# A change to a kernel

A Trainium2 kernel in Tile. Each change is traced through the code before it is run; then its result is given, and at the end why.

## The inputs

From the reference program:

~~~python
D_MODEL = 1024
BATCH = 1
SEQ = 512
DEPTH = 1
N_META = 16
BLOCK = 128
PAD_FRONT = BLOCK - N_META
WINDOW = 128
HEAD_DIM = 64
N_Q_HEADS = D_MODEL // HEAD_DIM
N_KV_HEADS = max(1, N_Q_HEADS // 8)
GQA_GROUP = N_Q_HEADS // N_KV_HEADS
ATT_WIDTH = N_Q_HEADS * HEAD_DIM
KV_WIDTH = N_KV_HEADS * HEAD_DIM
ROPE_THETA = 10000.0
RWKV_HEAD = 64
RWKV_HEADS = D_MODEL // RWKV_HEAD
RWKV_WIDTH = RWKV_HEADS * RWKV_HEAD
LORA_W = max(32, int(round(1.8 * D_MODEL ** 0.5 / 32)) * 32)
LORA_A = max(32, int(round(1.8 * D_MODEL ** 0.5 / 32)) * 32)
LORA_G = max(32, int(round(0.6 * D_MODEL ** 0.8 / 32)) * 32)
RWKV_COLS = 3 * RWKV_WIDTH + LORA_W + LORA_A + LORA_G
GN_EPS = 64e-5
GATE_COLS = 2 * D_MODEL
IN_COLS = ATT_WIDTH + 2 * KV_WIDTH + RWKV_COLS + GATE_COLS
D_FF = int(round(8 * D_MODEL / 3 / 256)) * 256
RMS_EPS = 1e-6
NEG = -1e30
kernel_name = "hybrid_swa_sink_rwkv7_macaron_meta"
_first_inputs = setup_inputs
~~~

The reference program's inputs, by name, type and shape:

~~~text
x: float32 [1, 512, 1024]
meta_tokens: float32 [16, 1024]
norm_ffn1: float32 [1, 1024]
ffn1_w_in: float32 [1, 1024, 5632]
ffn1_w_out: float32 [1, 2816, 1024]
norm_mix: float32 [1, 1024]
w_in: float32 [1, 1024, 6688]
rwkv_mu: float32 [1, 3360]
sinks: float32 [1, 16]
w0: float32 [1, 1024]
w2: float32 [1, 64, 1024]
a0: float32 [1, 1024]
a2: float32 [1, 64, 1024]
g2: float32 [1, 160, 1024]
k_k: float32 [1, 1024]
k_a: float32 [1, 1024]
r_k: float32 [1, 16, 64]
lnx_w: float32 [1, 1024]
lnx_b: float32 [1, 1024]
w_attn_branch: float32 [1, 1024, 1024]
w_rwkv_branch: float32 [1, 1024, 1024]
w_out: float32 [1, 1024, 1024]
norm_ffn2: float32 [1, 1024]
ffn2_w_in: float32 [1, 1024, 5632]
ffn2_w_out: float32 [1, 2816, 1024]
norm_final: float32 [1024]
~~~

## The kernel

This version passes the check below. Parts that the changes do not touch are left out, as marked.

~~~python
from contextlib import ExitStack
import numpy as np
import concourse.bass as bass
import concourse.tile as tile
from concourse import mybir
from concourse._compat import with_exitstack
F32 = mybir.dt.float32
F32R = mybir.dt.float32r
BF16 = mybir.dt.bfloat16
I32 = mybir.dt.int32
AF = mybir.ActivationFunctionType
OP = mybir.AluOpType
AX = mybir.AxisListType
PSUM = bass.MemoryType.PSUM
P = 128
D = 1024
KD = D // P
NMETA = 16
SEQ = 512
# ... lines 20 to 41 stand in the diff
SCW = 17 + NCH * 65
VEC = {}
_o = 0
for _n, _w in (("g1", 8), ("gm", 8), ("g2", 8), ("gf", 8), ("mul", 3), ("muk", 8), ("mur", 8), ("muv", 8), ("w0", 8),
               ("a0", 8), ("kk", 8), ("ka", 8), ("rk", 8), ("lw", 8), ("lb", 8), ("sink", 8)):
    VEC[_n] = _o
    _o += _w
# ... lines 49 to 56 stand in the diff
def win_cols():
    o = 0
    q0, k0, v0 = 0, 1024, 1152
    r0 = 1280
    rk, rv, wd, ad, gd = r0 + 1024, r0 + 2048, r0 + 3072, r0 + 3136, r0 + 3200
# ... lines 62 to 76 left out
class Ctx:
    pass
@with_exitstack
def hybrid_layer(ctx: ExitStack, tc: tile.TileContext, a, phases="all"):
    nc = tc.nc
    g = Ctx()
    const = ctx.enter_context(tc.tile_pool(name="const", bufs=1))
    wp = ctx.enter_context(tc.tile_pool(name="wp", bufs=3))
    vec = const.tile([P, NV], F32, name="vec")
    con = const.tile([P, NCON], F32, name="con")
    mean = const.tile([P, 1], F32, name="mean")
    nc.gpsimd.memset(mean, 1.0 / D)
    up = ctx.enter_context(tc.tile_pool(name="up", bufs=1))
    def V(n, j=0):
        return vec[:, VEC[n] + j:VEC[n] + j + 1]
    def C(n):
# ... lines 93 to 124 stand in the diff
        return [pt[:, 0, :]], [slice(0, 512)], pt[:, 0, :]
    class Norm:
        def __init__(self, n, gain, tmp, operand=True):
            self.n, self.gain, self.tmp = n, gain, tmp
            if operand:
                self.uh = up.tile([P, KD, NT], F32R, name="uh")
                self.ul = up.tile([P, KD, NT], F32R, name="ul")
            self.rstd = up.tile([P, NT], F32, name="rstd")
            self.operand = operand
        def tile(self, k, h, square=True):
            n = self.n
            if self.operand:
                nc.scalar.activation(out=self.uh[:, k, :n], in_=h, func=AF.Identity, scale=V(self.gain, k))
                nc.vector.scalar_tensor_tensor(out=self.ul[:, k, :n], in0=h, scalar=V(self.gain, k), in1=self.uh[:, k, :n].bitcast(F32),
                                               op0=OP.mult, op1=OP.subtract)
            if square:
                self.square(k, h)
        def square(self, k, h):
# ... lines 143 to 146 left out
            else:
                sq = self.tmp.tile([P, NT], F32, name="rms_sq", tag="t")[:, :n]
# ... lines 149 to 165 left out
    def split(x, hi, lo):
        nc.scalar.copy(out=hi, in_=x)
        nc.vector.tensor_tensor(out=lo, in0=x, in1=hi.bitcast(F32), op=OP.subtract)
    def ffn(h, n, nm, w_in, w_out, gain, squares=None):
        with ExitStack() as es:
            big = es.enter_context(tc.tile_pool(name="ffn", bufs=1))
            tmp = es.enter_context(tc.tile_pool(name="ffn_t", bufs=4))
            ps2 = es.enter_context(tc.tile_pool(name="ffn_ps", bufs=3, space=PSUM))
# ... lines 174 to 178 left out
                pg = ps2.tile([P, 2, 512], F32, name="dn")
                og, cuts, vg = outs_of(pg, n)
                dense(og, w_in[j, :, 0], nm.uh, nm.ul, KD, cuts)
                pu = ps2.tile([P, 2, 512], F32, name="dn")
# ... lines 183 to 199 left out
                po = ps2.tile([P, 2, 512], F32, name="dn")
# ... lines 201 to 209 left out
    def rsqrt(pool, x, n, eps, cap=3e38, tag="n", scale=1.0):
        y = pool.tile([P, 16], F32, name=tag + "y")[:, :n]
        t = pool.tile([P, 16], F32, name=tag + "t")[:, :n]
        if eps:
            xs = pool.tile([P, 16], F32, name=tag + "x")[:, :n]
            nc.vector.tensor_scalar(out=xs, in0=x, scalar1=eps, scalar2=None, op0=OP.add)
            x = xs
        nc.vector.tensor_scalar(out=y.bitcast(I32), in0=x.bitcast(I32), scalar1=-0.5, scalar2=1597463007.0, op0=OP.mult, op1=OP.add)
        for c in (-3.0, -12.0, -768.0):
            nc.vector.tensor_mul(out=t, in0=y, in1=x)
            nc.vector.tensor_mul(out=t, in0=t, in1=y)
            nc.vector.scalar_tensor_tensor(out=y, in0=t, scalar=c, in1=y, op0=OP.add, op1=OP.mult)
        nc.vector.tensor_scalar(out=y, in0=y, scalar1=-scale / 8192, scalar2=cap, op0=OP.mult, op1=OP.min)
        return y
    dram = ctx.enter_context(tc.tile_pool(name="dram", bufs=1, space=bass.MemoryType.DRAM))
# ... lines 225 to 228 left out
    REAL = slice(NMETA, NT)
    ident = C("ident")
    LO, HI = slice(0, 64), slice(64, 128)
    HALVES = [slice(0, HT), slice(HT, NT)]
    FULL = [REAL]
    def mixer(nm):
        uh, ul, rstd = nm.uh, nm.ul, nm.rstd
        es = ctx.enter_context(ExitStack())
        cp = es.enter_context(tc.tile_pool(name="mx_c", bufs=1))
        ring = es.enter_context(tc.tile_pool(name="mx_r", bufs=2))
        tp = es.enter_context(tc.tile_pool(name="mx_t", bufs=1))
        sp = es.enter_context(tc.tile_pool(name="mx_s", bufs=2))
        ap = es.enter_context(tc.tile_pool(name="mx_a", bufs=2))
        ps = es.enter_context(tc.tile_pool(name="mx_ps", bufs=2, space=PSUM))
        dsc = es.enter_context(tc.tile_pool(name="mx_d", bufs=2, space=bass.MemoryType.DRAM))
        def bank(tag):
            return ps.tile([P, 512], F32, name="p" + tag, tag=tag, bufs=BANKS[tag])
# ... lines 246 to 263 stand in the diff
        nc.vector.tensor_scalar(out=omka, in0=vec[:, VEC["ka"]:VEC["ka"] + 8], scalar1=-1.0, scalar2=1.0, op0=OP.mult, op1=OP.add)
# ... lines 265 to 276 stand in the diff
            tm = sp.tile([P, NT + 2], F32, name="tm", bufs=1)
            nc.gpsimd.memset(tm[:M, 0:1], 0.0)
            mu = vec[:M, VEC["mul"] + mu_i:VEC["mul"] + mu_i + 1]
            for c, pt in dense_it(src, HALVES, M):
                if pt is None:
                    yield
                    continue
                nc.vector.tensor_mul(out=o[:M, c], in0=rstd[:M, c], in1=pt)
                nc.scalar.activation(out=tm[:M, c.start + 1:c.stop + 1], in_=o[:M, c], func=AF.Identity, scale=mu)
                nc.vector.scalar_tensor_tensor(out=o[:M, c], in0=o[:M, c], scalar=omm[:M, mu_i:mu_i + 1], in1=tm[:M, c],
# ... lines 287 to 301 stand in the diff
            nc.vector.tensor_mul(out=t4, in0=x1, in1=s)
            nc.gpsimd.tensor_sub(out=t1, in0=t1, in1=t2)
            nc.gpsimd.tensor_add(out=t3, in0=t3, in1=t4)
            return t1, t3
        def qkv():
            rc, rs = T("al"), T("sx")
            nc.sync.dma_start(out=rc, in_=a["rc"])
# ... lines 309 to 333 stand in the diff
                for hf in range(2):
                    for c, pt in dense_it(a["win"][T_Q + 2 * gq + hf], FULL):
                        if pt is None:
                            yield
# ... lines 338 to 381 stand in the diff
                                                           scalar=NEG, op0=OP.add, op1=OP.max, accum_out=mx[:, hp:hp + 1])
                        yield
                    sink = vec[:, VEC["sink"] + 4 * kv:VEC["sink"] + 4 * kv + 4]
                    nm = ap.tile([P, 4], F32, name="nm")
                    sm = ap.tile([P, 4], F32, name="sm")
# ... lines 387 to 391 left out
                    for hp in range(4):
                        nc.scalar.activation(out=st[:, hp, :n], in_=st[:, hp, :n], func=AF.Exp, bias=nm[:, hp:hp + 1],
                                             accum_out=rsum[:, hp:hp + 1])
                    nc.vector.tensor_add(out=rsum, in0=rsum, in1=sm)
                    nc.vector.reciprocal(out=rsum, in_=rsum)
                    for hp in range(4):
# ... lines 398 to 419 stand in the diff
            for i in range(2 * KD):
                for c, pt in dense_it(a["win"][T_G + i], FULL):
# ... lines 422 to 509 stand in the diff
            G.g1 = [ring.tile([P, NCH + 1, P], F32, name="g1e", bufs=RB["g1"]), ring.tile([P, NCH + 1, P], F32, name="g1o", bufs=RB["g1"])]
            G.g2 = ring.tile([P, NCH + 1, CH], F32, name="gg2", bufs=RB["g2"])
            G.gy = [ring.tile([P, NCH, CH], F32, name="gye", bufs=RB["gy"]), ring.tile([P, NCH, CH], F32, name="gyo", bufs=RB["gy"])]
            KBT = ring.tile([P, NCH + 1, P], F32, name="kbt", bufs=1)
# ... lines 514 to 516 left out
            for h, U in ((0, LO), (1, HI)):
                g1 = G.g1[h]
# ... lines 519 to 530 left out
            rkk = E1[:, :SEQ]
# ... lines 532 to 539 left out
            for h, U, Vr in ((0, LO, HI), (1, HI, LO)):
                g1, gy = G.g1[h], G.gy[h]
# ... lines 542 to 560 left out
                nc.sync.dma_start(out=G.Ls[17 * h:17 * h + 9].rearrange("c s t -> s c t"), in_=G.g2[u:u + 32, :, 0:32])
                nc.sync.dma_start(out=G.Ls[17 * h + 9:17 * h + 17].rearrange("c s t -> s c t"), in_=G.g2[u + 32:u + 64, 1:, 32:64])
            for x in late:
                mask(*x)
# ... lines 565 to 572 stand in the diff
            nc.gpsimd.memset(G.W[HI, 0, 0, :], 0.0)
            nc.gpsimd.memset(G.W[LO, 0, 1, :], 0.0)
            for c0, n in ((0, 1), (1, 4), (5, 4)):
                pt = bank("s")
# ... lines 577 to 580 left out
                for i in range(n):
                    c = c0 + i
                    t0, m = (0, NMETA) if c == 0 else (NMETA + CH * (c - 1), CH)
# ... lines 584 to 588 left out
        def stage_i(j, G):
            Xs = dsc.tile([34, 33, 32], F32, name="Xs")
            LT = sp.tile([102, 32, 32], F32, name="LT", bufs=1)
            X = sp.tile([102, 11, 32], F32, name="X", bufs=1)
# ... lines 593 to 599 stand in the diff
                nc.vector.tensor_tensor(out=tmp[:, :n, :w], in0=LT[:, c:c + 1, c + 1:32].to_broadcast([102, n, w]),
                                        in1=X[:, :n, c:c + 1].to_broadcast([102, n, w]), op=OP.mult)
                nc.vector.tensor_add(out=X[:, :n, c + 1:32], in0=X[:, :n, c + 1:32], in1=tmp[:, :n, :w])
                if c % 8 == 7:
# ... lines 604 to 606 left out
            G.xt = ring.tile([P, NCH + 1, CH], F32, name="xt", bufs=RB["xt"])
# ... lines 608 to 615 left out
            yield from pause("inv")
            yield from assemble(G)
        def assemble(G):
            x11 = sp.tile([P, NCH, 32], F32, name="x11", bufs=1)
# ... lines 620 to 633 stand in the diff
                    nc.tensor.matmul(pt[u:u + 32, 32 * c:32 * c + 32], w1[u + 32:u + 64, c, :], G.xt[u + 32:u + 64, c + 1, 32:64],
                                     start=True, stop=True)
                nc.scalar.copy(out=G.xt[u:u + 32, 1:, 32:64], in_=pt[u:u + 32, 0:256].rearrange("p (c x) -> p c x", x=32))
            yield
        def stage_b(j, G):
            py = G.py = bank("y")
            nc.tensor.matmul(py, zb, zb[:, 0:1].to_broadcast([1, 512]), start=True, stop=False)
            W = G.W
# ... lines 642 to 645 left out
            for c in range(NCH + 1):
                pz = bank("c")[:, :CH]
                z = sp.tile([P, CH], F32, name="z")
                for h, U, Vr in heads:
                    K = Vr if c == 0 else slice(0, P)
# ... lines 651 to 665 left out
                if c < NCH:
# ... lines 667 to 669 left out
                    for h, U, Vr in heads:
                        if c == 0:
                            nc.vector.tensor_scalar(out=W[U, 1, h, :], in0=pS[U], scalar1=G.f[U, 0:1], scalar2=None, op0=OP.mult)
                        else:
                            nc.vector.scalar_tensor_tensor(out=W[U, c + 1, h, :], in0=pS[U], scalar=G.f[U, c:c + 1], in1=sf[U],
                                                           op0=OP.mult, op1=OP.add)
                for h, U, Vr in heads:
                    if c > 0:
                        nc.tensor.matmul(yout(c, h), G.gy[h][:, c - 1, :], W[:, c, h, :], start=False, stop=(c >= NCH - 1 and h == 1))
# ... lines 679 to 684 stand in the diff
            s1, s2 = sp.tile([P, 8], F32, name="gs1"), sp.tile([P, 8], F32, name="gs2")
            for q, gr in enumerate(grp):
                nc.scalar.activation(out=ys[:, gr], in_=py[:, gr], func=AF.Copy, accum_out=s1[:, q:q + 1])
            nc.vector.tensor_scalar(out=s1, in0=s1, scalar1=-1.0 / CH, scalar2=None, op0=OP.mult)
# ... lines 689 to 693 left out
            for q, gr in enumerate(grp):
                nc.vector.tensor_scalar(out=yn[:, gr], in0=ys[:, gr], scalar1=s1[:, q:q + 1], scalar2=rv[:, q:q + 1], op0=OP.add,
                                        op1=OP.mult)
            yield
            pt = bank("t")
# ... lines 699 to 705 stand in the diff
            nc.sync.dma_start(out=gb, in_=a["g2b"][:, P * j:P * j + P])
            pt = bank("t")
            nc.tensor.matmul(pt, ga, sg1[:, REAL], start=True, stop=False)
            nc.tensor.matmul(pt, gb, sg2[:, REAL], start=False, stop=True)
# ... lines 710 to 763 stand in the diff
        hp = es.enter_context(tc.tile_pool(name="hp", bufs=1))
        h = hp.tile([P, KD, NT], F32, name="h")
        t0 = es.enter_context(tc.tile_pool(name="t0", bufs=2))
        nm = Norm(NT, "gm" if phases == "mix" else "g1", t0)
        for k in range(KD):
# ... lines 769 to 775 left out
        else:
            for k in range(KD):
                nm.square(k, h[:, k, :])
            with tc.tile_pool(name="mx0", bufs=2, space=PSUM) as p:
# ... lines 780 to 785 left out
    with ExitStack() as es:
        hp = es.enter_context(tc.tile_pool(name="hp3", bufs=1))
        h = hp.tile([P, KD, SEQ], F32, name="h")
        nc.sync.dma_start(out=h, in_=hD[:, :, REAL])
        with ExitStack() as e2:
            bp = e2.enter_context(tc.tile_pool(name="br", bufs=1))
            tp = e2.enter_context(tc.tile_pool(name="br_t", bufs=8))
            ps2 = e2.enter_context(tc.tile_pool(name="br_ps", bufs=4, space=PSUM))
            xh, xl = [], []
            for p in (bp, up, bp):
                xh.append(p.tile([P, KD, NT], F32R, name="uh")[:, :, :SEQ] if p is up else p.tile([P, KD, SEQ], F32R, name="xh%d" % len(xh)))
                xl.append(p.tile([P, KD, NT], F32R, name="ul")[:, :, :SEQ] if p is up else p.tile([P, KD, SEQ], F32R, name="xl%d" % len(xl)))
# ... lines 798 to 806 left out
                    pt = ps2.tile([P, 2, 512], F32, name="dn")
# ... lines 808 to 816 left out
                pt = ps2.tile([P, 2, 512], F32, name="dn")
# ... lines 818 to 833 left out
def constants():
    c = np.zeros((P, NCON), np.float32)
    def put(n, x):
        c[:x.shape[0], CON[n]:CON[n] + x.shape[1]] = x
    put("ident", np.eye(P, dtype=np.float32))
    i = np.arange(P)[:, None] % CH
    jj = np.arange(192)[None, :]
    win = np.where((jj > i) & (jj <= 128 + i), 0.0, 8 * NEG).astype(np.float32)
    z = np.zeros((P, NMETA), np.float32)
# ... lines 843 to 859 stand in the diff
    ang = np.arange(NT, dtype=np.float32)[None, :] * inv[:, None]
    return np.tile(np.cos(ang), (4, 1)).astype(np.float32), np.tile(np.sin(ang), (4, 1)).astype(np.float32)
def prepare(x, meta_tokens, norm_ffn1, ffn1_w_in, ffn1_w_out, norm_mix, w_in, rwkv_mu, sinks, w0, w2, a0, a2, g2, k_k, k_a,
            r_k, lnx_w, lnx_b, w_attn_branch, w_rwkv_branch, w_out, norm_ffn2, ffn2_w_in, ffn2_w_out, norm_final):
# ... lines 864 to 873 left out
    mu = rwkv_mu[0]
    for n, y in (("g1", norm_ffn1), ("gm", norm_mix), ("g2", norm_ffn2), ("gf", norm_final), ("mul", mu[3072:]),
                 ("muk", mu[1024:2048]), ("mur", mu[:1024]), ("muv", mu[2048:3072]), ("w0", w0), ("a0", a0), ("kk", k_k),
                 ("ka", k_a), ("rk", r_k), ("lw", lnx_w), ("lb", lnx_b)):
# ... lines 878 to 884 stand in the diff
        d[f"w{n}in"] = np.ascontiguousarray(np.stack([t[:KF], t[KF:]], 2))
        d[f"w{n}out"] = pack_w(wo[0])
# ... lines 887 to 893 stand in the diff
        d[n] = pack_w(w[0])
    return d
def kernel(**inputs):
    import concourse.bacc as bacc
# ... lines 898 to 909 left out
~~~

## The check

Each version is built for the chip and then run in the instruction-level simulator with its race detector on. The run must end, and the outputs must be finite and agree with the reference within bounds. A version can fail by a data race, a semaphore race, a deadlock, NaN or inf, wrong values, a read of memory that it has not written, or a refusal by the build. The simulator fills memory that was never written with NaN and refuses most reads of bytes that still belong to an earlier tile. Tile gives a tile its slot at its first write; tiles of one tag take their slots in the order in which the code first writes them, while other ready work may be reordered; a deadlock over slots is found when the kernel is built.

## Change 1, to the kernel above

~~~diff
--- before.py
+++ after.py
@@ -20,22 +20,23 @@
 NT = NMETA + SEQ
 HT = NT // 2
 DFF = 2816
+KW = 4
 KF = DFF // P
 NJ = 8
 CH = 64
 NCH = SEQ // CH
 NEG = -1e30
-TBUFS = {"k": 2, "r": 2, "v": 2, "sx": 2, "al": 2}
+TBUFS = {"k": 2, "r": 2, "v": 2, "sx": 2, "al": 2, "E2": 2, "kn": 2}
 BANKS = {"dn": 2, "att": 1, "s": 2, "c": 1, "t": 1, "y": 1}
-STEP = 8
-WBUFS = (3, 2, 2)
-RB = {"g1": 3, "gy": 2, "g2": 2, "W": 2, "kb": 2, "xt": 2, "bv": 2}
+ORDER = "lkdsnrve"
+WBUFS = (3, 4, 4)
+RB = {"g1": 3, "gy": 2, "g2": 2, "W": 2, "kb": 2, "xt": 2}
 COUNTS = []
-PAUSE = {"sq": 1, "rn": 1, "el": 1, "inv": 1, "x11": 1, "w1": 1}
-WEIGHT = {"stage_a1": 1, "stage_p": 1, "stage_i": 1, "stage_b": 1, "stage_t": 1, "att": 1}
-ATT = (-1, 7)
-GATES = {7: 16}
-PRIO = {'stage_b': 200}
+PAUSE = {"sq": 1, "rn": 1, "el": 1, "inv": 1}
+PLAN = {"qkv": (-4, 1), "stage_a1": (-3, 1.03), "stage_p": (-1.89, 1), "stage_i": (-1, 0.946), "stage_b": (-0.145, 0.532),
+        "stage_t": (1, 0.557), "att": (-1.146, 0.897), "gate": (6.897, 0.128)}
+STEPS = {"qkv": 30, "stage_a1": 19, "stage_p": 12, "stage_i": 9, "stage_b": 27, "stage_t": 5, "att": 14, "gate": 2}
+GATE = 0.247
 S_DECAY = float(np.exp(np.float32(-0.5)))
 GN_EPS = 64e-5
 RMS_EPS = 1e-6
@@ -49,8 +50,7 @@
 NV = _o
 CON, CONW = {}, {}
 _o = 0
-for _n, _w in (("ident", 128), ("am", 208), ("bones", 128),
-               ("scan", SCW), ("xinit", 352)):
+for _n, _w in (("ident", 128), ("am", 208), ("bones", 128)):
     CON[_n], CONW[_n] = _o, _w
     _o += _w
 NCON = _o
@@ -93,32 +93,28 @@
         return con[:, CON[n]:CON[n] + CONW[n]]
     def half(ap):
         return ap.rearrange("p (h t) -> p h t", h=2)
-    def load_w(src, K, M=P, eng=None):
-        hi = wp.tile([P, KD, P], F32R, name="whi", bufs=WBUFS[1])
-        lo = wp.tile([P, KD, P], F32R, name="wlo", bufs=WBUFS[2])
-        for k in range(0, K, KD // 2):
-            n = min(KD // 2, K - k)
-            raw = wp.tile([P, KD // 2, P], F32, name="raw", bufs=WBUFS[0])[:, :n, :M]
-            c = slice(k, k + n)
-            nc.sync.dma_start(out=raw, in_=src[:, c, :])
-            nc.scalar.copy(out=hi[:, c, :M], in_=raw)
-            (eng or nc.vector).tensor_tensor(out=lo[:, c, :M], in0=raw, in1=hi[:, c, :M].bitcast(F32), op=OP.subtract)
+    def load_w(src, n, M=P, eng=None):
+        hi = wp.tile([P, KW, P], F32R, name="whi", bufs=WBUFS[1])[:, :n, :M]
+        lo = wp.tile([P, KW, P], F32R, name="wlo", bufs=WBUFS[2])[:, :n, :M]
+        raw = wp.tile([P, KW, P], F32, name="raw", bufs=WBUFS[0])[:, :n, :M]
+        nc.sync.dma_start(out=raw, in_=src)
+        nc.scalar.copy(out=hi, in_=raw)
+        (eng or nc.vector).tensor_tensor(out=lo, in0=raw, in1=hi.bitcast(F32), op=OP.subtract)
         return hi, lo
     ready = []
     def preload(src):
-        ready.append(load_w(src, KD))
+        ready.extend(load_w(src[:, k:k + KW, :], KW) for k in range(0, KD, KW))
+    def products(o, hi, lo, xh, xl, c, k, last):
+        nc.tensor.matmul(o, hi, xh[:, k, c], start=(k == 0), stop=False)
+        nc.tensor.matmul(o, hi, xl[:, k, c], start=False, stop=False)
+        nc.tensor.matmul(o, lo, xh[:, k, c], start=False, stop=last)
     def dense(outs, src, xh, xl, K, cuts, M=P):
-        done = 0
-        while done < K:
-            n = min(KD, K - done)
-            hi, lo = ready.pop() if ready else load_w(src[:, done:done + n, :], n, M)
+        for k0 in range(0, K, KW):
+            n = min(KW, K - k0)
+            hi, lo = ready.pop(0) if ready else load_w(src[:, k0:k0 + n, :], n, M)
             for o, c in zip(outs, cuts):
                 for k in range(n):
-                    kk = done + k
-                    nc.tensor.matmul(o, hi[:, k, :M], xh[:, kk, c], start=(kk == 0), stop=False)
-                    nc.tensor.matmul(o, hi[:, k, :M], xl[:, kk, c], start=False, stop=False)
-                    nc.tensor.matmul(o, lo[:, k, :M], xh[:, kk, c], start=False, stop=(kk == K - 1))
-            done += n
+                    products(o, hi[:, k, :], lo[:, k, :], xh, xl, c, k0 + k, k0 + k == K - 1)
     def outs_of(pt, n):
         if n == NT:
             return [pt[:, 0, :HT], pt[:, 1, :HT]], [slice(0, HT), slice(HT, NT)], pt[:, :, :HT]
@@ -246,18 +242,23 @@
         def T(tag, n=NT):
             return tp.tile([P, SCW], F32, name="t" + tag, bufs=TBUFS.get(tag, 1))[:, :n]
         def dense_it(src, cuts, M=P):
-            hi, lo = load_w(src, KD, M, nc.gpsimd)
+            w = []
             for c in cuts:
                 pt = bank("dn")[:M, :c.stop - c.start]
-                for k in range(KD):
-                    nc.tensor.matmul(pt, hi[:, k, :M], uh[:, k, c], start=(k == 0), stop=False)
-                    nc.tensor.matmul(pt, hi[:, k, :M], ul[:, k, c], start=False, stop=False)
-                    nc.tensor.matmul(pt, lo[:, k, :M], uh[:, k, c], start=False, stop=(k == KD - 1))
-                    if k % STEP == STEP - 1 and k < KD - 1:
+                for q in range(KD // KW):
+                    if len(w) == q:
+                        w.append(load_w(src[:, KW * q:KW * q + KW, :], KW, M, nc.gpsimd))
+                    for k in range(KW):
+                        products(pt, w[q][0][:, k, :], w[q][1][:, k, :], uh, ul, c, KW * q + k, KW * q + k == KD - 1)
+                    if KW * q + KW < KD:
                         yield None, None
                 yield c, pt
         zb = cp.tile([1, P], BF16, name="zb")
         nc.gpsimd.memset(zb, 0.0)
+        keep = cp.tile([P, SCW], BF16, name="keep")
+        nc.gpsimd.memset(keep, 1.0)
+        nc.gpsimd.memset(keep[:, 0:1], 0.0)
+        nc.gpsimd.memset(keep[:, 17:SCW:65], 0.0)
         omm = cp.tile([P, 27], F32, name="omm")
         nc.vector.tensor_scalar(out=omm, in0=vec[:, VEC["mul"]:VEC["mul"] + 27], scalar1=-1.0, scalar2=1.0, op0=OP.mult, op1=OP.add)
         omka = cp.tile([P, 8], F32, name="omka")
@@ -265,12 +266,14 @@
         hw0 = cp.tile([P, 16], F32, name="hw0")
         nc.vector.tensor_scalar(out=hw0, in0=vec[:, VEC["w0"]:VEC["w0"] + 16], scalar1=0.5, scalar2=None, op0=OP.mult)
         ind1 = con[:, CON["bones"]:CON["bones"] + P:CH]
-        lwa = cp.tile([P, NT], F32, name="lwa")
+        xw = cp.tile([P, NT], F32R, name="xw")
+        xa = cp.tile([P, NT], F32R, name="xa")
         sg1 = cp.tile([P, NT], F32, name="sg1")
         sg2 = cp.tile([32, NT], F32, name="sg2")
-        kD = dram.tile([P, NT], F32, name="kD")
-        vD = dram.tile([P, NT], F32, name="vD")
-        qD = dram.tile([NCH, P, 512], F32, name="qD")
+        kD = dram.tile([2, CH, NT], F32, name="kD")
+        vD = dram.tile([NT, P], F32, name="vD")
+        qD = dram.tile([NCH, 2, CH, 512], F32, name="qD")
+        bD = dram.tile([NJ, P, SEQ], F32, name="bD")
         def affine(x, out=None):
             nc.gpsimd.tensor_scalar(out=x if out is None else out, in0=x, scalar1=0.5, scalar2=0.5, op0=OP.mult, op1=OP.add)
         def project(src, mu_i, o, M=P):
@@ -287,15 +290,20 @@
                                                op0=OP.mult, op1=OP.add)
                 yield
         def loras():
+            lwa = T("kn")
             yield from project(a["win"][T_LORA], 0, lwa)
-            nc.scalar.activation(out=lwa[0:64], in_=lwa[0:64], func=AF.Tanh)
+            nc.scalar.activation(out=lwa[LO], in_=lwa[LO], func=AF.Tanh)
+            for x, R, S in ((xw, LO, HI), (xa, HI, LO)):
+                nc.scalar.copy(out=x[R], in_=lwa[R])
+                nc.vector.tensor_tensor(out=x[S], in0=lwa[R], in1=x[R].bitcast(F32), op=OP.subtract)
             yield from project(a["win"][T_LORA + 1], 1, sg1)
             yield from project(a["wgd"], 2, sg2, M=32)
             for t in (sg1, sg2):
                 nc.scalar.activation(out=t, in_=t, func=AF.Tanh, scale=0.5)
                 affine(t)
         def rotate(x1, x2, c, s, rows, n):
-            t1, t2, t3, t4 = (T(q)[:rows, :n] for q in ("yx", "ys", "E2", "gs"))
+            t1, t2 = (T(q)[:rows, :n] for q in ("ys", "gs"))
+            t3, t4 = (ap.tile([P, 512], F32, name="ld")[:rows, :n] for _ in range(2))
             nc.vector.tensor_mul(out=t1, in0=x1, in1=c)
             nc.vector.tensor_mul(out=t2, in0=x2, in1=s)
             nc.vector.tensor_mul(out=t3, in0=x2, in1=c)
@@ -309,25 +317,33 @@
             nc.sync.dma_start(out=rs, in_=a["rs"])
             nc.vector.tensor_mul(out=rc, in0=rc, in1=rstd)
             nc.vector.tensor_mul(out=rs, in0=rs, in1=rstd)
+            vf = T("E2")
             for c, pt in dense_it(a["win"][T_VQ], HALVES):
                 if pt is None:
                     yield
                     continue
-                t = T("gs", HT)
-                nc.vector.tensor_mul(out=t, in0=rstd[:, c], in1=pt)
-                nc.sync.dma_start(out=vD[:, c], in_=t)
+                nc.vector.tensor_mul(out=vf[:, c], in0=rstd[:, c], in1=pt)
+                yield
+            for t0, n in ((0, 4), (512, 1)):
+                m = min(P, NT - t0)
+                pt = bank("att")
+                for q in range(n):
+                    nc.tensor.transpose(out=pt[:m, P * q:P * q + P], in_=vf[:, t0 + P * q:t0 + P * q + m], identity=ident)
+                vt = ap.tile([P, 512], F32, name="ld")
+                nc.scalar.copy(out=vt[:m, :P * n], in_=pt[:m, :P * n])
+                nc.sync.dma_start(out=vD[t0:t0 + m * n].rearrange("(q t) d -> t q d", q=n),
+                                  in_=vt[:m, :P * n].rearrange("t (q d) -> t q d", d=P))
                 yield
             for c, pt in dense_it(a["win"][T_KQ], HALVES):
                 if pt is None:
                     yield
                     continue
-                x1, x2 = T("cs", HT)[0:64], T("sq", HT)[0:64]
+                x1, x2 = T("E2", HT)[0:64], T("E2", HT)[0:64]
                 nc.scalar.copy(out=x1, in_=pt[0:64])
                 nc.scalar.copy(out=x2, in_=pt[64:128])
-                o1, o2 = rotate(x1, x2, rc[0:64, c], rs[0:64, c], 64, HT)
-                for kv in range(2):
-                    nc.sync.dma_start(out=kD[64 * kv:64 * kv + 32, c], in_=o1[32 * kv:32 * kv + 32])
-                    nc.sync.dma_start(out=kD[64 * kv + 32:64 * kv + 64, c], in_=o2[32 * kv:32 * kv + 32])
+                for o, x in enumerate(rotate(x1, x2, rc[0:64, c], rs[0:64, c], 64, HT)):
+                    for kv in range(2):
+                        nc.sync.dma_start(out=kD[kv, 32 * o:32 * o + 32, c], in_=x[32 * kv:32 * kv + 32])
                 yield
             for gq in range(4):
                 pq = []
@@ -338,44 +354,52 @@
                             continue
                         pq.append(pt)
                         yield
-                o1, o2 = rotate(pq[0], pq[1], rc[:, REAL], rs[:, REAL], P, SEQ)
-                kv = gq // 2
-                for hh in range(4):
-                    hd = 4 * (gq % 2) + hh
-                    for o, r0 in ((o1, 64 * kv), (o2, 64 * kv + 32)):
-                        nc.sync.dma_start(out=qD[:, r0:r0 + 32, CH * hd:CH * hd + CH].rearrange("b p t -> p b t"),
-                                          in_=o[32 * hh:32 * hh + 32].rearrange("p (b t) -> p b t", b=NCH))
+                for o, x in enumerate(rotate(pq[0], pq[1], rc[:, REAL], rs[:, REAL], P, SEQ)):
+                    for hh in range(4):
+                        hd = 4 * (gq % 2) + hh
+                        nc.sync.dma_start(out=qD[:, gq // 2, 32 * o:32 * o + 32, CH * hd:CH * hd + CH].rearrange("b p t -> p b t"),
+                                          in_=x[32 * hh:32 * hh + 32].rearrange("p (b t) -> p b t", b=NCH))
                 yield
         def attend():
             for b in range(NCH):
                 n = min(NMETA + CH * (b + 1), 208)
-                qb = ap.tile([P, 512], F32, name="qb", bufs=1)
-                nc.sync.dma_start(out=qb, in_=qD[b])
-                kx = ap.tile([P, 208], F32, name="kx", bufs=1)
-                vx = ap.tile([P, 208], F32, name="vx", bufs=1)
-                for F, X in ((kD, kx), (vD, vx)):
-                    w = NT - SEQ + CH * (b + 1)
-                    nc.sync.dma_start(out=X[:, 0:n - NMETA], in_=F[:, w - (n - NMETA):w])
-                    nc.sync.dma_start(out=X[:, n - NMETA:n], in_=F[:, 0:NMETA])
-                parts = [(0, min(n, P))] + ([(P, n)] if n > P else [])
-                vt = ap.tile([P, 2, P], F32, name="vt", bufs=1)
-                pt = bank("att")
+                nw, w0 = n - NMETA, NMETA + CH * (b + 1) - (n - NMETA)
+                parts = [(0, n)] if n <= P else [(0, n // 2), (n // 2, n)]
+                am = C("am")[:, 208 - n:]
+                vr = ap.tile([P, 512], F32, name="ld").rearrange("k (q v d) -> k q v d", q=4, v=2)
+                vt = ap.tile([P, 2, 2, 2, CH], F32R, name="vt", bufs=1)
                 for q, (k0, k1) in enumerate(parts):
-                    nc.tensor.transpose(out=pt[:k1 - k0, P * q:P * q + P], in_=vx[:, k0:k1], identity=ident)
-                for q, (k0, k1) in enumerate(parts):
-                    nc.scalar.copy(out=vt[:k1 - k0, q, :], in_=pt[:k1 - k0, P * q:P * q + P])
-                yield
-                am = C("am")[:, 208 - n:]
+                    m = min(k1, nw) - k0
+                    src = vD.rearrange("t (v d) -> t v d", v=2)
+                    nc.sync.dma_start(out=vr[:m, q], in_=src[w0 + k0:w0 + k0 + m])
+                    if k0 + m < k1:
+                        nc.sync.dma_start(out=vr[m:k1 - k0, q], in_=src[0:NMETA])
+                np_, m = len(parts), parts[0][1]
+                nc.scalar.copy(out=vt[:m, :np_, :, 0, :], in_=vr[:m, :np_])
+                nc.vector.tensor_tensor(out=vt[:m, :np_, :, 1, :], in0=vr[:m, :np_], in1=vt[:m, :np_, :, 0, :].bitcast(F32), op=OP.subtract)
                 for kv in range(2):
-                    rows = slice(64 * kv, 64 * kv + 64)
+                    qr = ap.tile([P, 512], F32, name="ld")
+                    kr = ap.tile([P, 512], F32, name="ld")[:, :n]
+                    for R in (LO, HI):
+                        nc.sync.dma_start(out=qr[R], in_=qD[b, kv])
+                        nc.sync.dma_start(out=kr[R, 0:nw], in_=kD[kv, :, w0:w0 + nw])
+                        nc.sync.dma_start(out=kr[R, nw:n], in_=kD[kv, :, 0:NMETA])
+                    qs = ap.tile([P, 512], F32R, name="qs", bufs=1)
+                    kx = ap.tile([P, 2, 208], F32R, name="kx", bufs=1)
+                    nc.scalar.copy(out=qs, in_=qr)
+                    nc.gpsimd.tensor_tensor(out=qs[HI], in0=qr[HI], in1=qs[HI].bitcast(F32), op=OP.subtract)
+                    nc.scalar.copy(out=kx[:, 0, :n], in_=kr)
+                    nc.gpsimd.tensor_tensor(out=kx[:, 1, :n], in0=kr, in1=kx[:, 0, :n].bitcast(F32), op=OP.subtract)
+                    yield
                     st = ap.tile([P, 4, 208], F32, name="st", bufs=1)
                     mx = ap.tile([P, 4], F32, name="mx")
                     for i in range(2):
                         pt = bank("att")
                         for k in range(2):
                             hp = 2 * i + k
-                            nc.tensor.matmul(pt[:, 208 * k:208 * k + n], qb[rows, P * hp:P * hp + P], kx[rows, :n],
-                                             start=True, stop=True)
+                            for hl in range(2):
+                                nc.tensor.matmul(pt[:, 208 * k:208 * k + n], qs[:, P * hp:P * hp + P], kx[:, hl, :n], start=(hl == 0),
+                                                 stop=(hl == 1))
                         for k in range(2):
                             hp = 2 * i + k
                             nc.vector.tensor_tensor_reduce(out=st[:, hp, :n], in0=pt[:, 208 * k:208 * k + n], in1=am, scale=0.125,
@@ -398,22 +422,24 @@
                         nc.vector.tensor_scalar(out=st[:, hp, :n], in0=st[:, hp, :n], scalar1=rsum[:, hp:hp + 1], scalar2=None,
                                                 op0=OP.mult)
                     yield
-                    pTs = []
+                    po = bank("t")
                     for q, (k0, k1) in enumerate(parts):
+                        m = k1 - k0
                         pt = bank("att")
                         for hp in range(4):
-                            nc.tensor.transpose(out=pt[:k1 - k0, P * hp:P * hp + P], in_=st[:, hp, k0:k1], identity=ident)
-                        pT = ap.tile([P, 512], F32, name="pT")
-                        nc.scalar.copy(out=pT[:k1 - k0], in_=pt[:k1 - k0])
-                        pTs.append(pT)
-                    yield
-                    po = bank("att")
-                    for q, (k0, k1) in enumerate(parts):
-                        nc.tensor.matmul(po[0:64], vt[:k1 - k0, q, rows], pTs[q][:k1 - k0], start=(q == 0), stop=(q == len(parts) - 1))
-                    ov = po[0:64].rearrange("d (p h t) -> d p h t", p=4, h=2)
+                            nc.tensor.transpose(out=pt[:m, P * hp:P * hp + P], in_=st[:, hp, k0:k1], identity=ident)
+                        ph, pl = (ap.tile([P, 512], F32R, name=x, bufs=1) for x in ("ph", "pl"))
+                        split(pt[:m], ph[:m], pl[:m])
+                        w = vt[:m, q, kv].rearrange("k l d -> k (l d)")
+                        nc.tensor.matmul(po, w, ph[:m], start=(q == 0), stop=False)
+                        nc.tensor.matmul(po, w, pl[:m], start=False, stop=(q == len(parts) - 1))
+                        yield
+                    lo = ap.tile([P, 512], F32, name="ld")[0:64]
+                    nc.scalar.copy(out=lo, in_=po[HI])
                     ao = ap.tile([P, 4, CH], F32, name="ao", bufs=1)
                     for hh in range(2):
-                        nc.scalar.copy(out=ao[64 * hh:64 * hh + 64], in_=ov[:, :, hh, :])
+                        v = lambda x: x.rearrange("d (p h t) -> d p h t", p=4, h=2)[:, :, hh, :]
+                        nc.vector.tensor_add(out=ao[64 * hh:64 * hh + 64], in0=v(po[LO]), in1=v(lo))
                     nc.sync.dma_start(out=aD[:, 4 * kv:4 * kv + 4, CH * b:CH * b + CH], in_=ao)
                     yield
         def gates():
@@ -422,88 +448,104 @@
                     if pt is None:
                         yield
                         continue
-                    t = T(("cs", "sq", "kn", "E2")[i % 4], SEQ)
+                    t = T(("k", "ys", "kn", "E2")[i % 4], SEQ)
                     nc.vector.tensor_mul(out=t, in0=rstd[:, c], in1=pt)
                     nc.scalar.activation(out=t, in_=t, func=AF.Tanh, scale=0.5)
                     affine(t)
                     nc.sync.dma_start(out=gD[i], in_=t)
                     yield
-        def expand(y, nb, out, n=P):
-            yx = T("yx", P * nb)
-            nc.scalar.copy(out=yx.rearrange("p (b t) -> p b t", t=CH), in_=y[:, :2 * nb].unsqueeze(2).to_broadcast([P, 2 * nb, CH]))
-            for b in range(nb):
-                nc.tensor.matmul(out[:, P * b:P * b + n], yx[:, P * b:P * b + P], ident[:, P - n:], start=True, stop=True)
         def pause(n):
             for _ in range(PAUSE[n]):
                 yield
         def chunks(x):
             return x.rearrange("p (c t) -> p c t", t=CH)
         def stage_a1(j, G):
-            G.k, G.r, G.v, G.sx, G.al = T("k"), T("r"), T("v"), T("sx", SCW), T("al")
+            parts = {"k": a1_k, "r": a1_r, "v": a1_v, "l": a1_lora, "s": a1_sums, "n": a1_norm, "d": a1_decay, "e": a1_end}
+            for p in ORDER:
+                yield from parts[p](j, G)
+        def a1_k(j, G):
+            G.k = T("k")
             yield from project(a["win"][T_KRV + 3 * j], 3 + j, G.k)
+        def a1_r(j, G):
+            G.r = T("r")
             yield from project(a["win"][T_KRV + 3 * j + 1], 11 + j, G.r)
+        def a1_v(j, G):
+            G.v = T("v")
             yield from project(a["win"][T_KRV + 3 * j + 2], 19 + j, G.v)
-            w = sp.tile([P, P], F32, name="wa2", bufs=1)
-            nc.sync.dma_start(out=w, in_=a["wa2"][:, P * j:P * j + P])
-            sx = G.sx
+        def a1_lora(j, G):
+            sx, al = G.sx, G.al = T("sx", SCW), T("al")
+            w = sp.tile([P, 2, P], F32, name="wa2", bufs=1)
+            wh = sp.tile([P, 2, P], F32R, name="wa2h", bufs=1)
+            wl = sp.tile([P, 2, P], F32R, name="wa2l", bufs=1)
+            nc.sync.dma_start(out=w, in_=a["wa2"][:, :, P * j:P * j + P])
+            nc.scalar.copy(out=wh, in_=w)
+            nc.vector.tensor_tensor(out=wl, in0=w, in1=wh.bitcast(F32), op=OP.subtract)
             sxr = sx[:, 17:].rearrange("p (c x) -> p c x", x=65)
             nc.gpsimd.memset(sx[:, 0:1], 0.0)
             nc.gpsimd.memset(sx[:, 17:SCW:65], 0.0)
             for q, c in enumerate((slice(0, NMETA + 256), slice(NMETA + 256, NT))):
                 m = NMETA * (1 - q)
                 pt = bank("dn")[:, :c.stop - c.start]
-                nc.tensor.matmul(pt, w[LO], lwa[LO, c], start=True, stop=True)
+                nc.tensor.matmul(pt, wh[:, 0, :], xw[:, c], start=True, stop=False)
+                nc.tensor.matmul(pt, wl[:, 0, :], xw[:, c], start=False, stop=True)
                 act = lambda o, i: nc.scalar.activation(out=o, in_=i, func=AF.Tanh, scale=0.5, bias=hw0[:, j:j + 1])
                 if m:
                     act(sx[:, 1:17], pt[:, :m])
                 act(sxr[:, 4 * q:4 * q + 4, 1:65], chunks(pt[:, m:]))
+            affine(sx[:, 1:17])
+            affine(sxr[:, :, 1:65])
             yield
             for c in HALVES:
                 pt = bank("dn")[:, :HT]
-                nc.tensor.matmul(pt, w[HI], lwa[HI, c], start=True, stop=True)
-                nc.scalar.activation(out=G.al[:, c], in_=pt, func=AF.Tanh, scale=0.5, bias=hw0[:, 8 + j:9 + j])
-            affine(sx[:, 1:17])
-            affine(sxr[:, :, 1:65])
-            affine(G.al)
-            yield
-            yield from stage_n(j, G)
-        def stage_n(j, G):
-            k, sx, al = G.k, G.sx, G.al
-            sq = T("sq")
-            nc.scalar.activation(out=sq, in_=k, func=AF.Square, scale=V("kk", j))
+                nc.tensor.matmul(pt, wh[:, 1, :], xa[:, c], start=True, stop=False)
+                nc.tensor.matmul(pt, wl[:, 1, :], xa[:, c], start=False, stop=True)
+                nc.scalar.activation(out=al[:, c], in_=pt, func=AF.Tanh, scale=0.5, bias=hw0[:, 8 + j:9 + j])
+            affine(al)
+            yield
+        def a1_sums(j, G):
+            kn = G.kn = T("kn")
+            nc.scalar.activation(out=kn, in_=G.k, func=AF.Square, scale=V("kk", j))
             yield from pause("sq")
-            pt = bank("s")
+            pt = bank("dn")
             for b in range(5):
                 s0 = min(P * b, NT - P)
-                nc.tensor.matmul(pt[:, 2 * b:2 * b + 2], sq[:, s0:s0 + P], ind1, start=True, stop=True)
-            rn = rsqrt(sp, pt[:, 0:10], 10, 0.0, 1e12)
+                nc.tensor.matmul(pt[:, 2 * b:2 * b + 2], kn[:, s0:s0 + P], ind1, start=True, stop=True)
+            ss = sp.tile([P, 16], F32, name="ss", bufs=1)[:, :10]
+            nc.vector.tensor_copy(out=ss, in_=pt[:, 0:10])
+            G.rn = rsqrt(sp, ss, 10, 0.0, 1e12)
             yield from pause("rn")
-            cs = T("cs", SCW)
-            nc.vector.tensor_tensor_scan(out=cs, data0=C("scan"), data1=sx, initial=0.0, op0=OP.mult, op1=OP.add)
+        def a1_norm(j, G):
+            pt = bank("dn")
+            nc.tensor.transpose(out=pt[0:10, 0:P], in_=G.rn, identity=ident)
+            rw = sp.tile([10, P], F32, name="rw")
+            nc.scalar.copy(out=rw, in_=pt[0:10, 0:P])
+            rnD = dsc.tile([2, NT], F32, name="rnD")
+            nc.sync.dma_start(out=rnD[:, 0:512].rearrange("h (b t) -> b h t", t=P), in_=rw[0:8])
+            nc.sync.dma_start(out=rnD[:, 512:NT], in_=rw[8:10, P - NT + 512:P])
+            for h in range(2):
+                nc.sync.dma_start(out=G.kn[CH * h:CH * h + CH], in_=rnD[h:h + 1, :].to_broadcast([CH, NT]))
+            yield
+        def a1_decay(j, G):
+            cs, sx = T("E2", SCW), G.sx
+            nc.vector.tensor_tensor_scan(out=cs, data0=keep, data1=sx, initial=0.0, op0=OP.mult, op1=OP.add)
             csr = cs[:, 17:].rearrange("p (c x) -> p c x", x=65)
             cm = sp.tile([P, 8], F32, name="cm")
             fx = sp.tile([P, 8], F32, name="fx")
             nc.vector.tensor_copy(out=cm, in_=csr[:, :, 32])
             nc.vector.tensor_tensor(out=csr, in0=csr, in1=cm.unsqueeze(2).to_broadcast([P, 8, 65]), op=OP.subtract)
             nc.vector.tensor_tensor(out=fx, in0=cs[:, 16:16 + 65 * 7 + 1:65], in1=cm, op=OP.add)
-            G.f = ring.tile([P, 8], F32, name="f")
+            G.f = ring.tile([P, 8], F32, name="f", bufs=3)
             nc.scalar.activation(out=G.f, in_=fx, func=AF.Exp, scale=-S_DECAY)
-            E1, E2 = G.E1, G.E2 = sx, T("E2", SCW)
-            nc.scalar.activation(out=E1, in_=cs, func=AF.Exp, scale=-S_DECAY)
-            nc.scalar.activation(out=E2, in_=cs, func=AF.Exp, scale=S_DECAY)
-            yield
-            t2, k2 = sq, k
-            nc.scalar.activation(out=t2, in_=al, func=AF.Identity, scale=V("ka", j), bias=omka[:, j:j + 1])
-            kn = G.kn = T("kn")
-            pe = bank("s")
-            expand(rn, 4, pe)
-            nc.vector.scalar_tensor_tensor(out=kn[:, :512], in0=k[:, :512], scalar=V("kk", j), in1=pe, op0=OP.mult, op1=OP.mult)
-            pe = bank("s")
-            expand(rn[:, 8:10], 1, pe, NT - 512)
-            nc.vector.scalar_tensor_tensor(out=kn[:, 512:], in0=k[:, 512:], scalar=V("kk", j), in1=pe[:, 0:NT - 512],
-                                           op0=OP.mult, op1=OP.mult)
-            nc.vector.tensor_mul(out=k2, in0=k, in1=t2)
-            nc.gpsimd.tensor_mul(out=al, in0=kn, in1=al)
+            G.E1, G.E2 = sx, cs
+            nc.scalar.activation(out=sx, in_=cs, func=AF.Exp, scale=-S_DECAY)
+            nc.scalar.activation(out=cs, in_=cs, func=AF.Exp, scale=S_DECAY)
+            yield
+        def a1_end(j, G):
+            t2 = sp.tile([P, NT + 2], F32, name="tm", bufs=1)[:, :NT]
+            nc.scalar.activation(out=t2, in_=G.al, func=AF.Identity, scale=V("ka", j), bias=omka[:, j:j + 1])
+            nc.vector.scalar_tensor_tensor(out=G.kn, in0=G.k, scalar=V("kk", j), in1=G.kn, op0=OP.mult, op1=OP.mult)
+            nc.vector.tensor_mul(out=G.k, in0=G.k, in1=t2)
+            nc.gpsimd.tensor_mul(out=G.al, in0=G.kn, in1=G.al)
             yield
         def stage_p(j, G):
             r, v, k2, kn, bb, E1, E2 = G.r, G.v, G.k, G.kn, G.al, G.E1, G.E2
@@ -565,8 +607,8 @@
             yield
             pb = bank("s")
             nc.tensor.matmul(pb, C("bones"), rkk, start=True, stop=True)
-            G.bv = ring.tile([P, SEQ], F32, name="bv", bufs=RB["bv"])
-            nc.vector.tensor_mul(out=G.bv, in0=v[:, REAL], in1=pb)
+            nc.vector.tensor_mul(out=rkk, in0=v[:, REAL], in1=pb)
+            nc.sync.dma_start(out=bD[j], in_=rkk)
             yield
             G.W = ring.tile([P, NCH + 1, 2, CH], F32, name="W", bufs=RB["W"])
             G.kb = ring.tile([P, NCH + 1, P], F32, name="kb", bufs=RB["kb"])
@@ -593,7 +635,7 @@
             tmp = sp.tile([102, 11, 32], F32, name="xtmp", bufs=1)
             for q in range(3):
                 nc.sync.dma_start(out=LT[34 * q:34 * q + 34], in_=G.Ls)
-            nc.gpsimd.tensor_copy(out=X, in_=con[0:102, CON["xinit"]:CON["xinit"] + 352].rearrange("p (i s) -> p i s", s=32))
+            nc.sync.dma_start(out=X, in_=a["xinit"])
             yield
             for c in range(31):
                 n, w = c // 3 + 1, 31 - c
@@ -620,14 +662,14 @@
             w1 = sp.tile([P, NCH, 32], F32, name="w1", bufs=1)
             for u in (0, 64):
                 nc.vector.transpose(out=x11[u:u + 32], in_=G.xt[u:u + 32, 1:, 0:32])
-            yield from pause("x11")
+            yield
             pt = bank("t")
             for u in (0, 64):
                 for c in range(NCH):
                     nc.tensor.matmul(pt[u + 32:u + 64, 32 * c:32 * c + 32], G.g2[u:u + 32, c + 1, 32:64], x11[u:u + 32, c, :],
                                      start=True, stop=True)
                 nc.scalar.copy(out=w1[u + 32:u + 64], in_=pt[u + 32:u + 64, 0:256].rearrange("p (c x) -> p c x", x=32))
-            yield from pause("w1")
+            yield
             pt = bank("t")
             for u in (0, 64):
                 for c in range(NCH):
@@ -679,6 +721,8 @@
                 yield
         def stage_t(j, G):
             py = G.py
+            bv = T("bv", SEQ)
+            nc.sync.dma_start(out=bv, in_=bD[j])
             ys, yn = T("ys", SEQ), T("gs", SEQ)
             yc = ys
             grp = [slice(CH * q, CH * q + CH) for q in range(8)]
@@ -699,7 +743,7 @@
             for b in range(4):
                 nc.tensor.transpose(out=pt[:, P * b:P * b + P], in_=yn[:, P * b:P * b + P], identity=ident)
             nc.scalar.activation(out=yc, in_=pt, func=AF.Identity, scale=V("lw", j), bias=V("lb", j))
-            nc.gpsimd.tensor_add(out=yc, in0=yc, in1=G.bv)
+            nc.gpsimd.tensor_add(out=yc, in0=yc, in1=bv)
             yield
             ga, gb = sp.tile([P, P], F32, name="ga", bufs=1), sp.tile([32, P], F32, name="gb", bufs=1)
             nc.sync.dma_start(out=ga, in_=a["g2a"][:, P * j:P * j + P])
@@ -710,54 +754,49 @@
             nc.vector.tensor_mul(out=ys, in0=yc, in1=pt)
             nc.sync.dma_start(out=rD[j], in_=ys)
             yield
-        def merge(gens):
-            live = [[gen, 0, n] for gen, n in gens]
-            while live:
-                live.sort(key=lambda x: x[1] / x[2])
-                x = live[0]
+        def run(tasks):
+            left = [[t0, t0, span / n, gen, dep] for t0, span, n, gen, dep in tasks]
+            done = set()
+            while left:
+                x = min((x for x in left if x[4] is None or x[4] in done), key=lambda x: x[0])
                 try:
-                    pr = PRIO.get(x[0].__name__, 0)
-                    if pr:
-                        with tc.high_priority(offset=pr):
-                            next(x[0])
-                    else:
-                        next(x[0])
-                    x[1] += 1
+                    next(x[3])
+                    x[0] += x[2]
                 except StopIteration:
-                    COUNTS.append((x[0].__name__, x[1]))
-                    live.remove(x)
-        def gate_part(n):
-            yield from first(gate, n)
-        def att_part(n):
-            yield from first(att, n)
-        def first(gen, n):
+                    done.add(x[3])
+                    left.remove(x)
+        def counted(gen):
+            n = 0
+            for _ in gen:
+                n += 1
+                yield
+            COUNTS.append((gen.__name__, n))
+        def part(gen, n):
             for _ in range(n):
-                if next(gen, "end") == "end":
-                    return
-                yield
-        NA1, NP, NI, NB, NT_, NATT, NQ = 6 + 6 * KD // STEP, 13, 9, 27, 6, 88, 4 + 12 * KD // STEP
+                next(gen, None)
+                yield
         for _ in loras():
             pass
-        att, gate = attend(), gates()
-        G = [Ctx() for _ in range(NJ + 3)]
-        merge([(stage_a1(0, G[0]), NA1), (qkv(), NQ)])
-        for j in range(-2, NJ + 1):
-            g = []
-            for stage, i, n in ((stage_t, j - 1, NT_), (stage_b, j, NB), (stage_i, j + 1, NI), (stage_p, j + 2, NP),
-                                (stage_a1, j + 3, NA1)):
-                if 0 <= i < NJ:
-                    g.append((stage(i, G[i]), n * WEIGHT[stage.__name__]))
-            if ATT[0] <= j < ATT[1]:
-                n = -(-NATT // (ATT[1] - ATT[0]))
-                g.append((att_part(n), n * WEIGHT["att"]))
-            n = GATES.get(j, 0)
-            if n:
-                g.append((gate_part(n * KD // STEP), n * KD // STEP))
-            merge(g)
-        for _ in att:
-            raise AssertionError("attention is left over")
-        for _ in gate:
-            pass
+        G = [Ctx() for _ in range(NJ)]
+        tasks = []
+        def add(name, pos, gen, dep=None):
+            off, span = PLAN[name]
+            gen = counted(gen)
+            tasks.append((pos + off, span, STEPS[name], gen, dep))
+            return gen
+        qk = add("qkv", 0, qkv())
+        for j in range(NJ):
+            g = None
+            for stage in (stage_a1, stage_p, stage_i, stage_b, stage_t):
+                g = add(stage.__name__, j, stage(j, G[j]), g)
+        att, gate, last = attend(), gates(), qk
+        for b in range(NCH):
+            last = add("att", b, part(att, 14), last)
+        last = None
+        for i in range(16):
+            last = add("gate", GATE * i, part(gate, 2), last)
+        run(tasks)
+        assert next(att, None) is None and next(gate, None) is None
         es.close()
     nc.scalar.dma_start(out=vec, in_=a["vec"])
     with ExitStack() as es:
@@ -843,17 +882,12 @@
     put("am", np.concatenate([win, z], 1))
     b = (np.arange(P)[:, None] // CH == np.arange(P)[None, :] // CH).astype(np.float32)
     put("bones", b)
-    sc = np.ones((P, SCW), np.float32)
-    sc[:, 0] = 0
-    sc[:, 17::65] = 0
-    put("scan", sc)
     x = np.zeros((102, 11, 32), np.float32)
     for gcol in range(3):
         for ii in range(11):
             if 3 * ii + gcol < 32:
                 x[34 * gcol:34 * gcol + 34, ii, 3 * ii + gcol] = 1
-    put("xinit", x.reshape(102, 352))
-    return c
+    return c, x
 def rope_tables():
     half = 32
     inv = (np.float32(10000.0) ** (-np.arange(half, dtype=np.float32) / np.float32(half))).astype(np.float32)
@@ -878,7 +912,7 @@
         col(n, y)
     v[:, VEC["sink"]:VEC["sink"] + 8] = np.repeat(sinks[0].reshape(8, 2).T, CH, 0)
     d["vec"] = v
-    d["con"] = constants()
+    d["con"], d["xinit"] = constants()
     d["rc"], d["rs"] = rope_tables()
     for n, wi, wo in (("1", ffn1_w_in, ffn1_w_out), ("2", ffn2_w_in, ffn2_w_out)):
         t = pack_w(wi[0])
@@ -887,7 +921,7 @@
     tiles, extra = win_cols()
     d["win"] = pack_w(w_in[0], tiles)
     d["wgd"] = np.ascontiguousarray(w_in[0][:, extra].reshape(KD, P, 32).transpose(1, 0, 2))
-    d["wa2"] = np.concatenate([w2[0], a2[0]], 0)
+    d["wa2"] = np.stack([np.concatenate([w[0], w[0]], 0) for w in (w2, a2)], 1)
     d["g2a"] = np.ascontiguousarray(g2[0][:P])
     d["g2b"] = np.ascontiguousarray(g2[0][P:])
     for n, w in (("wa", w_attn_branch), ("wr", w_rwkv_branch), ("wo", w_out)):
~~~

### Trace

1. Hunks in order.
- Constants: `KW = 4`; `E2` and `kn` get 2 slots; `whi`/`wlo` get 4; the `bv` ring goes; `PLAN`, `STEPS` and `GATE` are new; `con` loses `scan` and `xinit`.
- `load_w`, `preload`, `products`, `dense`, `dense_it`: blocks of 4 k-tiles.
- `keep` (BF16), `xw`/`xa` (F32R), DRAM `kD`, `vD`, `qD`, `bD` reshaped or new.
- `loras`, `rotate`, `qkv`: `lwa` on tag `kn`, tag `ld`, V transposed in bank `att`.
- `attend`: F32R hi/lo operands, `po` in bank `t`.
- `gates`: tags `k`, `ys`, `kn`, `E2`.
- `stage_a1` split into parts; norms go through DRAM `rnD`.
- `stage_p`/`stage_t`: `bD`; `stage_i`: `xinit` by DMA.
- `merge` becomes `run`; host `constants`, `wa2`, `xinit`.

2. Weight blocks. Old `whi` was 2 x 8 x 128 x 4 = 8192 bytes, new is 4 x 4 x 128 x 4 = 8192. For K=22, `k0` runs 0, 4, ..., 20 with n=4 and finally 2; `start` holds at k=0 and `stop` at k=21. `preload` appends blocks 0:4 and 4:8, and `ready.pop(0)` takes them in that order. In `dense_it` with two cuts, `len(w) == q` loads blocks 0 and 1 in the first cut and reuses them in the second: two of four slots are held. The left-out `preload` calls cannot be counted; one preload occupies two slots.

3. LoRA. `xw[LO]` is the rounded value and `xw[HI]` is the remainder of `lwa[LO]`; both DVE inputs start at partition 0. For `xa` both start at 64. Host `wa2` is `concatenate([w, w])` stacked on axis 1, shape [128, 2, 1024], so each half holds the full 64-row weight. `wh` then `wl` against `xw` gives (wh+wl)(hi+lo). All 128 rows of `xw` and `xa` are written before use.

4. Part order `lkdsnrve`. `sx` and `al` are made in `l`; `k` in `k`; the scan reads `sx` in `d`; `s` squares `G.k` into `kn`; `n` replaces `kn` by the norms; `e` reads `al` into `t2` before overwriting it. Does anything need `r` or `v` early? Only `stage_p`, whose `dep` is the a1 task. `keep` is 1 except at column 0 and 17::65, the pattern of the old `scan`; 0 and 1 are exact in BF16, and DVE converts stream inputs to fp32.

5. Norm route. `rn` column 2b+h becomes row 2b+h of `rw`. `rnD[:, 0:512].rearrange("h (b t) -> b h t", t=P)` has shape [4, 2, 128], the source `rw[0:8]` is [8, 128]. Does the data match? Flattened, destination row (b, h) meets source row 2b+h, with 1024 elements on both sides. Whether the builder demands equal shapes is not shown by any printed line; the source keeps its partitions in dim 0 alone, as the Trainium skill requires (DMA page). This remains a risk. The tail `rw[8:10, 112:128]` holds tokens 400+112 = 512 to 527, going to `rnD[:, 512:528]`. All columns of `rnD` are written. The broadcast fills both halves of `kn` after the PE reads of its squares, an order Tile tracks.

6. V and K storage. t0=0: four transposes of 128 tokens, 512 columns, one bank. t0=512: m=16, one transpose. `vD` rows 0..511 and 512..527 are filled. `kD[kv, 32*o:...]` and `qD[:, gq // 2, 32*o:...]` preserve the old row meaning. `vf` uses one `E2` slot and is finished before `x1`, `x2` ask for both.

7. Attention shapes. b=0: n=80, nw=64, w0=16; `vr` rows 0..63 come from the window and 64..79 from the meta tokens. b=1: n=144, parts (0,72),(72,144); q=1 gives m=128-72=56, then rows 56..71 from meta. b=2 to 7: n=208, two parts of 104; for b=7, w0=528-192=336. Every `vr` row read through `[:m, :np_]` is written. In QK, `qs[LO]` is hi and `qs[HI]` is lo, while both halves of `kx` carry the same k; hl=0 and 1 add k hi and k lo. Group k=0 closes before the `start` of k=1, so clearing bits in that bank harms nothing. `po` rows 0..63 hold V hi, rows 64..127 hold V lo; `lo` copies the upper half and the add joins them with only one PSUM input. GpSimd touches `qr`, `qs`, `kr`, `kx`, all SBUF.

8. Tag `ld`, 2 slots: per block `vr`, then `qr`, `kr`, `lo` twice. `qr` is consumed before `lo` is written; `lo` is consumed before the later `kr`. `rotate` also uses `ld`, but the att tasks depend on `qk`. No circular wait follows.

9. Counting `run`. qkv yields 4+2+4+20 = 30. a1 yields 2+4+1+2+1+4+4+1 = 19. For attend the old count 1+2*5 = 11 per block matches NATT = 88, so the left-out lines hide no yield; new blocks yield 2*(5+parts), 12 for b=0 and 14 otherwise, total 110. Calls are 8*14 = 112, so the generator is exhausted. Gates yield 2*16 = 32 for 32 calls, and nothing is traced after the last yield. The assert is weak because yields return None too, but the counts close it.

10. Can the offsets deadlock? Bank `y`: stage_b(j+1) starts at j+0.855 while stage_t(j) starts at j+1, so the second `py` is requested before the first is read. Those reads are ACT copies into `ys`, needing nothing from stage_b(j+1); the request waits and then gets its slot. Bank `t`: `po` stays open over yields, yet its remaining work needs only `att`, `ph`, `pl`, and never another `t`. Gate i=1 asks for `ys` at 7.144 inside stage_t(6), and then holds a `dn` bank; stage_t(6) needs `t`, not `dn`, so it ends and releases.

11. Rings. `f(j)` is born at j-2.67 and last read near j+0.3; `f(j+3)` comes at j+0.33, with 3 slots, and a late reader would only delay it. `E2` lives from j-2.67 to about j-1.81, and its third user arrives at j-0.67. `sx(j+2)` starts at j-1, near the end of stage_p(j); stage_p needs nothing from that a1, so a wait is one-way. `tm`: a1_end runs at +0.976, before the next a1 at +1, so no project holds it. `dn`: qkv holds two banks only until -3, when a1(0) begins.

12. `bD[j]` is written from `rkk` after the bones matmul has read it, and read in stage_t, which depends on stage_b and through it on stage_p. `xinit` is [102, 11, 32] on both sides and `constants` returns two values, both unpacked. The loop that passes `d` to the kernel is left out.

13. Space. Main gains: `xw`/`xa` net 2112 bytes, `ph`/`pl` 4096, `wa2` set 2560, `keep` about 1.1 KiB, `kx`/`vt` about 1 KiB, `rw` 1 KiB. Losses: `con` 3556 and the `bv` ring 4096. `cs`, `sq`, `yx` balance the extra `E2`, `kn` and `bv`. Net growth is about 4 KiB; the total cannot be formed from the printed lines.

14. Weighing. No wrong index, unwritten byte or circular wait was found. The riskiest new access is the `rnD` write with differing shapes, whose flattened order agrees through row 2b+h; its acceptance by the build and the unseen space total are the open points. The forecast is a pass, with a build refusal as the main alternative.

Verdict before the run: it passes the check (chance of passing: 77 in 100).

### Result

The version passed the check.

## Why change 1 passed

A near version produced NaN or inf:

~~~text
NonfiniteError: aD_71 has 8192 nan elements, 12.5%
~~~

From that version to this one:

~~~diff
--- before.py
+++ after.py
@@ -36,5 +36,5 @@
 PLAN = {"qkv": (-4, 1), "stage_a1": (-3, 1.03), "stage_p": (-1.89, 1), "stage_i": (-1, 0.946), "stage_b": (-0.145, 0.532),
         "stage_t": (1, 0.557), "att": (-1.146, 0.897), "gate": (6.897, 0.128)}
-STEPS = {"qkv": 30, "stage_a1": 19, "stage_p": 12, "stage_i": 9, "stage_b": 27, "stage_t": 5, "att": 12, "gate": 2}
+STEPS = {"qkv": 30, "stage_a1": 19, "stage_p": 12, "stage_i": 9, "stage_b": 27, "stage_t": 5, "att": 14, "gate": 2}
 GATE = 0.247
 S_DECAY = float(np.exp(np.float32(-0.5)))
@@ -507,12 +507,14 @@
             nc.scalar.activation(out=kn, in_=G.k, func=AF.Square, scale=V("kk", j))
             yield from pause("sq")
-            pt = bank("s")
+            pt = bank("dn")
             for b in range(5):
                 s0 = min(P * b, NT - P)
                 nc.tensor.matmul(pt[:, 2 * b:2 * b + 2], kn[:, s0:s0 + P], ind1, start=True, stop=True)
-            G.rn = rsqrt(sp, pt[:, 0:10], 10, 0.0, 1e12)
+            ss = sp.tile([P, 16], F32, name="ss", bufs=1)[:, :10]
+            nc.vector.tensor_copy(out=ss, in_=pt[:, 0:10])
+            G.rn = rsqrt(sp, ss, 10, 0.0, 1e12)
             yield from pause("rn")
         def a1_norm(j, G):
-            pt = bank("s")
+            pt = bank("dn")
             nc.tensor.transpose(out=pt[0:10, 0:P], in_=G.rn, identity=ident)
             rw = sp.tile([10, P], F32, name="rw")
@@ -772,6 +774,5 @@
         def part(gen, n):
             for _ in range(n):
-                if next(gen, "end") == "end":
-                    return
+                next(gen, None)
                 yield
         for _ in loras():
@@ -791,9 +792,10 @@
         att, gate, last = attend(), gates(), qk
         for b in range(NCH):
-            last = add("att", b, part(att, 12), last)
+            last = add("att", b, part(att, 14), last)
         last = None
         for i in range(16):
             last = add("gate", GATE * i, part(gate, 2), last)
         run(tasks)
+        assert next(att, None) is None and next(gate, None) is None
         es.close()
     nc.scalar.dma_start(out=vec, in_=a["vec"])
~~~

The place that could most easily break is the fixed number of times `run` advances the single generator `attend()`. Each `kv` pass of a block yields once after `kx`, twice in the `i` loop, once after the `rsum` scaling, once per part and once after `aD`. For two `kv` that is 12 with one part (b=0) and 14 with two (b=1 to 7): 12 + 98 = 110. `part(att, 14)` gives 8 * 14 = 112 calls, so every `aD` write is traced.

The near version's `part(att, 12)` gives 96 calls, and 12 + 6 * 14 = 96 ends exactly at block 6's last yield. Block 7, columns 448 to 511, is never traced. The message fits: 8192 = 128 * 64 elements, 12.5% of 128 * 512, hence one [128, 512] piece of `aD` with one block missing. That the piece is one such slice is likely, since its reader is left out.

The rule comes from the code, and the NaN fill from the check's text. The new assert guards little: call 97 would yield None and satisfy it. On a chip the missing block would be whatever that DRAM held (not run).

The trace in hindsight. The forecast was right. Step 9 decided it: 110 yields against 112 calls, and the near version's message confirms the count, including that the left-out lines hide no yield. Step 14 ranked the `rnD` write as riskiest instead.

Two slips in step 10. "its remaining work needs only `att`, `ph`, `pl`" is false: it also needs an `ld` slot for `lo`, and `ao`. "Gate i=1 asks for `ys` at 7.144" is false: 7.144 is the first call, and `T(...)` comes in the second, planned at 7.144 + 0.064 = 7.208, still inside stage_t(6).

The pass settles the builder's acceptance of the `rnD` shapes and the space total. Steps 2 and 13 rested on left-out lines and said so.

To carry over. When one generator is driven by a fixed number of calls, count its yields per block, short and long blocks separately, and compare the sum with the calls; an assert that `next(gen, None) is None` cannot tell a bare yield from the end.
